# A change to a kernel

A Trainium2 kernel in Tile. Each change is traced through the code before it is run; then its result is given, and at the end why.

## The inputs

From the reference program:

~~~python
D_MODEL = 1024
BATCH = 1
SEQ = 256
DEPTH = 2
N_MIXERS = 4
HEAD_DIM = 64
Q_BLOCK = 128
D_FF = 2816
EPS = 1e-6
NEG = -1e30
FORCE = 1e9
NSA_HQ = 16
NSA_HKV = 4
CMP_BLOCK = 32
CMP_STRIDE = 16
CMP_HIDDEN = 256
SEL_BLOCK = 64
SEL_TOPK = 16
NSA_WINDOW = 512
NSA_IN = NSA_HQ * HEAD_DIM + 6 * NSA_HKV * HEAD_DIM + 3 * NSA_HQ
DIFF_H = 8
DIFF_IN = 3 * DIFF_H * 2 * HEAD_DIM
GDN_H = 8
GDN_DK = 128
GDN_DV = 128
GDN_CONV = 4
GDN_CHUNK = 64
GDN_QKV = GDN_H * (2 * GDN_DK + GDN_DV)
GDN_IN = GDN_QKV + 2 * GDN_H + GDN_H * GDN_DV
SWA_HQ = 16
SWA_HKV = 4
SWA_WINDOW = 128
SWA_IN = (SWA_HQ + 2 * SWA_HKV) * HEAD_DIM
kernel_name = "hybrid_nsa_diff_gdn_swa_macaron"
f32 = jnp.float32
~~~

The reference program's inputs, by name, type and shape:

~~~text
x: float32 [1, 256, 1024]
ffn1_norm: float32 [2, 1024]
ffn1_w_in: float32 [2, 1024, 5632]
ffn1_w_out: float32 [2, 2816, 1024]
mix_norm: float32 [2, 1024]
ffn2_norm: float32 [2, 1024]
ffn2_w_in: float32 [2, 1024, 5632]
ffn2_w_out: float32 [2, 2816, 1024]
nsa_w_in: float32 [1, 1024, 2608]
nsa_w_out: float32 [1, 1024, 1024]
nsa_q_norm: float32 [1, 64]
nsa_k_norm: float32 [1, 3, 64]
nsa_cmp_pos: float32 [1, 2, 32, 64]
nsa_cmp_w1: float32 [1, 2, 2048, 256]
nsa_cmp_w2: float32 [1, 2, 256, 64]
diff_w_in: float32 [1, 1024, 3072]
diff_w_out: float32 [1, 1024, 1024]
diff_q_norm: float32 [1, 64]
diff_k_norm: float32 [1, 64]
diff_lambda: float32 [1, 4, 64]
diff_subln: float32 [1, 128]
gdn_w_in: float32 [0, 1024, 4112]
gdn_w_out: float32 [0, 1024, 1024]
gdn_conv_w: float32 [0, 4, 3072]
gdn_a_log: float32 [0, 8]
gdn_dt_bias: float32 [0, 8]
gdn_o_norm: float32 [0, 128]
swa_w_in: float32 [0, 1024, 1536]
swa_w_out: float32 [0, 1024, 1024]
swa_q_norm: float32 [0, 64]
swa_k_norm: float32 [0, 64]
swa_sinks: float32 [0, 16]
~~~

## The kernel

This version passes the check below. Parts that the changes do not touch are left out, as marked.

~~~python
import math
from contextlib import ExitStack
import numpy as np
import concourse.bass as bass
import concourse.tile as tile
from concourse import mybir
from concourse._compat import with_exitstack
F32 = mybir.dt.float32
F32R = mybir.dt.float32r
I32 = mybir.dt.int32
AF = mybir.ActivationFunctionType
ALU = mybir.AluOpType
AX = mybir.AxisListType
P = 128
D = 1024
S = 256
KT = D // P
FF = 2816
NPAIR = FF // 256
EPS = 1e-6
DH = 64
HQ = 16
# ... lines 23 to 29 stand in the diff
C_R = 896
C_HM = 1152
C_RV = 1160
C_ONE = 1162
C_W = 1164
def _shape_constants():
# ... lines 36 to 40 left out
    slopes = 2.0 ** (-8.0 * np.arange(1, HQ + 1) / HQ)
    n = np.arange(NCMP)
    for tb in range(2):
# ... lines 44 to 55 left out
    return c
class Stream:
    def __init__(self, nc, wp, rb, sb):
        self.nc, self.wp, self.chunks = nc, wp, []
# ... lines 60 to 100 stand in the diff
                 nsa_w_in, nsa_w_out, nsa_q_norm, nsa_k_norm, nsa_cmp_pos, nsa_cmp_w1, nsa_cmp_w2,
                 diff_w_in, diff_w_out, diff_q_norm, diff_k_norm, diff_lambda, diff_subln, consts, out):
    nc = tc.nc
    pool = lambda name, bufs, **kw: ctx.enter_context(tc.tile_pool(name=name, bufs=bufs, **kw))
    cp = pool("cp", 1)
    xp = pool("xp", 1)
    wp = {k: pool("w" + k, 3) for k in ("raw", "hi", "lo")}
    wk = pool("wk", 2)
    bp = pool("bp", 1)
# ... lines 110 to 117 stand in the diff
        return f"{s}_{uid[0]}"
    def t8(name, dt=F32):
        return bp.tile([P, 2048], dt, tag="t8", bufs=5, name=nm(name))
    def t2(name, w=512, dt=F32):
        return wk.tile([P, 512], dt, tag="t2", bufs=8, name=nm(name))[:, :w]
    def t3(name, w=768):
        return wk.tile([P, 768], F32, tag="t3", bufs=3, name=nm(name))[:, :w]
    def tiny(name, w):
        return tp.tile([P, 32], F32, tag="tiny", bufs=24, name=nm(name))[:, :w]
    def halves(ap, n):
        return ap.rearrange("p (a b) -> p a b", a=n)
    x_nat = t8("xnat").rearrange("p (b d) -> p b d", b=2)
    xsrc = x[0].rearrange("(b p) d -> p b d", p=P)
    cst = cp.tile([P, C_W], F32, name="cst")
    rows_a = cp.tile([48, P], F32, name="rows_a")
    rows_b = cp.tile([40, P], F32, name="rows_b")
    gcol = cp.tile([P, 96], F32, name="gcol")
    w2sb = cp.tile([P, 2, 2, DH], F32, name="w2sb")
    lam = cp.tile([P, 256], F32, name="lam")
# ... lines 137 to 140 left out
    ident = cst[:, C_ID:C_ID + P]
    dp = cst[:, C_DP:C_DP + 256]
    biasc = cst[:, C_BC:C_BC + 512].rearrange("p (b h n) -> p b h n", b=2, n=NCMP)
    hmask = cst[:, C_HM:C_HM + 8]
# ... lines 145 to 151 stand in the diff
            o = 0
            for c0, wd in ranges:
# ... lines 154 to 160 stand in the diff
            for c in range(2):
# ... lines 162 to 168 stand in the diff
                src_cols("in", w_in, k0, 4, [(256 * p, 256), (FF + 256 * p, 256)])
            if p:
                src_cols("out", w_out, 2 * (p - 1), 2, [(0, D)])
        src_cols("out", w_out, 2 * (NPAIR - 1), 2, [(0, D)])
    def plan_proj(key, w, ranges, split):
        k0 = 0
        for nk in split:
            src_cols(key, w, k0, nk, ranges)
            k0 += nk
    def plan_op(w, order):
        for half, hg in order:
            src_cols("op%d%d" % (half, hg), w, 4 * hg, 4, [(512 * half, 512)])
    plan_ffn(ffn1_w_in[0], ffn1_w_out[0])
    wi = nsa_w_in[0]
    plan_proj("kc", wi, [(1024, 512)], (4, 4))
# ... lines 184 to 193 stand in the diff
    for key, c0 in (("dk0", 1024), ("dq0", 0), ("dv0", 2048), ("dk1", 1536), ("dq1", 512), ("dv1", 2560)):
# ... lines 195 to 225 stand in the diff
    posT = gcol[:, 56:88].rearrange("p (v i) -> p v i", v=2)
    def make_lambda():
        lpr = t2("lpr", 128)
        for c in range(2):
            nc.vector.tensor_tensor(lpr[:, c * DH:(c + 1) * DH], lam[:, 2 * c * DH:(2 * c + 1) * DH],
                                    lam[:, (2 * c + 1) * DH:(2 * c + 2) * DH], op=ALU.mult)
        lsum = tiny("lsum", 2)
        nc.vector.tensor_reduce(lsum, halves(lpr, 2), axis=AX.X, op=ALU.add)
        lexp = tiny("lexp", 2)
        nc.scalar.activation(lexp, lsum, AF.Exp)
        nc.vector.scalar_tensor_tensor(nlam, lexp[:, 1:2], -lam_init, lexp[:, 0:1], op0=ALU.add, op1=ALU.subtract)
    def rsqrt(v, n, out=None, np_=P):
        h, y, a = tiny("rh", n)[:np_], out if out is not None else tiny("ry", n)[:np_], tiny("ra", n)[:np_]
        nc.vector.tensor_scalar(h, v, -0.5, None, op0=ALU.mult)
        nc.vector.tensor_scalar(a.bitcast(I32), v.bitcast(I32), 1, None, op0=ALU.logical_shift_right)
        nc.vector.tensor_scalar(y.bitcast(I32), a.bitcast(I32), -1, 0x5F3759DF, op0=ALU.mult, op1=ALU.add)
        for _ in range(3):
# ... lines 243 to 246 left out
    class Norm:
        def __init__(self, g0):
            self.g0 = g0
            self.hi = xp.tile([P, KT, S], F32R, tag="xhi", name=nm("xhi"))
            self.lo = xp.tile([P, KT, S], F32R, tag="xlo", name=nm("xlo"))
# ... lines 252 to 265 left out
        def rms(self, ps):
            for tb in range(2):
                for c in range(2):
                    nc.tensor.matmul(ps[:, 2 * tb:2 * tb + 2], self.acc[:, c * S + tb * P:c * S + (tb + 1) * P], ones,
                                     start=(tb == 0 and c == 0), stop=c == 1, skip_group_check=True)
            v = tiny("v", 2)
            nc.vector.tensor_scalar(v, halves(ps[:, 0:4], 2)[:, :, 0], 1.0 / D, EPS, op0=ALU.mult, op1=ALU.add)
            self.r = xp.tile([P, 2], F32, tag="rcol", bufs=2, name=nm("rcol"))
            rsqrt(v, 2, self.r)
        def bcast(self, pb):
            for tb in range(2):
                nc.tensor.matmul(pb[:, tb * P:(tb + 1) * P], self.r[:, tb:tb + 1].to_broadcast([P, P]), ident,
                                 start=tb == 0, stop=True, skip_group_check=True)
            self.rb = xp.tile([P, S], F32, tag="rb", bufs=1, name=nm("rb"))
            nc.vector.tensor_copy(self.rb, pb[:, :S])
    def mm3(ps, wh, wl, xh, xl, start, stop):
        nc.tensor.matmul(ps, wh, xh, start=start, stop=False, skip_group_check=True)
        nc.tensor.matmul(ps, wh, xl, start=False, stop=False, skip_group_check=True)
        nc.tensor.matmul(ps, wl, xh, start=False, stop=stop, skip_group_check=True)
    def residual_bank(b, scale, nxt):
        xb = xT[:, 2 * b:2 * b + 2, :].rearrange("p k t -> p (k t)")
        nc.vector.scalar_tensor_tensor(xb, B[b], scale, xb, op0=ALU.mult, op1=ALU.add)
        nxt.bank(b)
    def ffn(nrm, nxt_g, last=False, first=False):
        hbuf = {}
        xn = None
        def stage1(p):
            gs = [B[4 + 2 * (p % 2)], B[5 + 2 * (p % 2)]]
            for half in range(2):
                hi, lo = W.next("in")
                hv = hi.rearrange("p (k c f) -> p k c f", k=4, c=2)
                lv = lo.rearrange("p (k c f) -> p k c f", k=4, c=2)
                for kk in range(4):
                    k = half * 4 + kk
                    for j in range(2):
# ... lines 301 to 310 stand in the diff
            sh = [t2("sh"), t2("sh")]
            for j in range(2):
                nc.vector.tensor_tensor(halves(ab[j], 2), halves(gs[j], 2), nrm.rb[:, None, :].to_broadcast([P, 2, S]), op=ALU.mult)
            for j in range(2):
# ... lines 315 to 317 left out
            for j in range(2):
                nc.scalar.copy(hh[:, j, :], sh[j][:, S:])
            for j in range(2):
                nc.vector.tensor_tensor(hl[:, j, :], sh[j][:, S:], hh[:, j, :].bitcast(F32), op=ALU.subtract)
            hbuf[p] = (hh, hl)
        def stage2(p, nxt=None):
            hh, hl = hbuf.pop(p)
            hi, lo = W.next("out")
            hv = hi.rearrange("p (j d) -> p j d", j=2)
            lv = lo.rearrange("p (j d) -> p j d", j=2)
            end = p == NPAIR - 1
            if last:
                for tb in range(2):
                    for ch in range(2):
                        yb = B[2 * tb + ch]
                        for j in range(2):
                            mm3(yb, hh[:, j, tb * P:(tb + 1) * P], hl[:, j, tb * P:(tb + 1) * P],
                                hv[:, j, ch * 512:(ch + 1) * 512], lv[:, j, ch * 512:(ch + 1) * 512],
                                p == 0 and j == 0, end and j == 1)
                        if end:
                            yo = t2("yo")
                            nc.vector.scalar_tensor_tensor(yo, yb, 0.5, xn[:, tb, ch * 512:(ch + 1) * 512],
                                                           op0=ALU.mult, op1=ALU.add)
                            nc.sync.dma_start(out[0, tb * P:(tb + 1) * P, ch * 512:(ch + 1) * 512], yo)
                return
            for d in range(KT):
                for j in range(2):
                    mm3(B[d // 2][:, (d % 2) * S:(d % 2 + 1) * S], hv[:, j, d * P:(d + 1) * P], lv[:, j, d * P:(d + 1) * P],
                        hh[:, j, :], hl[:, j, :], p == 0 and j == 0 and d % 2 == 0, end and j == 1)
                if end and d % 2:
# ... lines 348 to 358 stand in the diff
            if p == 0 and first:
# ... lines 360 to 367 stand in the diff
        nxt = Norm(nxt_g)
        stage2(NPAIR - 1, nxt)
        return nxt
    def proj(key, nrm, segs, split):
        tot = sum(sg[1] for sg in segs[0])
        k = 0
        for nk in split:
            hi, lo = W.next(key)
            hv = hi[:, :nk * tot].rearrange("p (k f) -> p k f", k=nk)
            lv = lo[:, :nk * tot].rearrange("p (k f) -> p k f", k=nk)
            for kk in range(nk):
                for tb in range(2):
                    o = 0
                    for ps, w, opens in segs[tb]:
                        mm3(ps, nrm.hi[:, k, tb * P:(tb + 1) * P], nrm.lo[:, k, tb * P:(tb + 1) * P],
                            hv[:, kk, o:o + w], lv[:, kk, o:o + w], k == 0 and opens, k == KT - 1)
                        o += w
                yield k
                k += 1
    def full(b):
        return [[(B[b], 512, True)], [(B[b + 1], 512, True)]]
    def qk_norm(b, nrm, r2, outs):
        ss = tiny("ss", 16)
        for tb in range(2):
# ... lines 392 to 395 left out
        for tb in range(2):
# ... lines 397 to 399 left out
        for tb in range(2):
# ... lines 401 to 405 left out
        nc.vector.tensor_tensor(r2, nrm.r, nrm.r, op=ALU.mult)
        nc.vector.tensor_scalar(r2, r2, 1.0 / DH, None, op0=ALU.mult)
        return r2
    def bias_tile(slope):
        b = wk.tile([P, 256], F32, tag="bias", bufs=3, name=nm("bias"))
        nc.gpsimd.tensor_scalar(b, dp, slope, None, op0=ALU.mult)
        return b
    def score_exp(ps, bias, p, mn, sm):
        nc.vector.tensor_tensor_reduce(p, ps, bias, 1.0, 3e38, op0=ALU.add, op1=ALU.min, accum_out=mn)
        nc.scalar.activation(p, p, AF.Exp, bias=mn, scale=-1.0, accum_out=sm)
    def out_proj(half, hg, oh, ol, nxt, scale):
        hi, lo = W.next("op%d%d" % (half, hg))
# ... lines 418 to 427 left out
        for _ in gen:
            pass
    class Fill:
        def __init__(self, gen):
            self.gen, self.live = gen, True
        def __call__(self, n=1):
            while self.live and n > 0:
                try:
                    next(self.gen)
# ... lines 437 to 439 left out
    def head_loop(n, qk, chain, tr, pv, fill, counts, mid=None):
        qk(0)
        chain(0)
        if mid:
            mid(0)
        for i in range(n):
            tr(i)
# ... lines 447 to 460 stand in the diff
        kcn = t8("kcn").rearrange("p (b h c d) -> p b h c d", b=2, h=8, c=2)
# ... lines 462 to 480 stand in the diff
        kn = [t2("kn"), t2("kn")]
        qk_norm(6, nrm, r2, kn)
        kd = t8("kd").rearrange("p (b h c d) -> p b h c d", b=2, h=8, c=2)
        for tb in range(2):
            nc.scalar.copy(kd[:, tb], halves(kn[tb], 8).unsqueeze(2).to_broadcast([P, 8, 2, DH]))
        kTh = t8("kTh", F32R).rearrange("p (h c s) -> p h c s", h=HKV, c=2)
        kTl = t8("kTl", F32R).rearrange("p (h c s) -> p h c s", h=HKV, c=2)
        def k_t(br, tb):
            pt = B[2 + tb]
            for h in range(HKV):
                nc.tensor.transpose(pt[:, h * P:(h + 1) * P], kd[:, tb, br * HKV + h].rearrange("p c d -> p (c d)"), ident)
            dst = kTh[:, :, br, tb * P:(tb + 1) * P]
            nc.scalar.activation(dst, halves(pt, HKV), AF.Copy, scale=gk[:, 1 + br:2 + br])
            nc.vector.scalar_tensor_tensor(kTl[:, :, br, tb * P:(tb + 1) * P], halves(pt, HKV), gk[:, 1 + br:2 + br],
                                           dst.bitcast(F32), op0=ALU.mult, op1=ALU.subtract)
        for k in proj("q0", nrm, full(0), (4, 4)):
            if k >= 4:
                k_t((k - 4) // 2, k % 2)
        def q_norm(b, dst):
            qn = [t2("qn"), t2("qn")]
            qk_norm(b, nrm, r2, qn)
            qhl = dst.rearrange("p (b h c d) -> p b h c d", b=2, h=8, c=2)
            for tb in range(2):
                t = qhl[:, tb]
                nc.scalar.copy(t[:, :, 0, :], halves(qn[tb], 8))
                nc.vector.tensor_tensor(t[:, :, 1, :], halves(qn[tb], 8), t[:, :, 0, :].bitcast(F32), op=ALU.subtract)
            return qhl
        qT = bp.tile([P, HQ, S], F32R, tag="qT", bufs=1, name=nm("qT"))
        def q_t(qhl, g, tb, hh, pt):
            for h in range(4):
                nc.tensor.transpose(pt[:, h * P:(h + 1) * P],
                                    qhl[:, tb, hh * 4 + h].rearrange("p c d -> p (c d)").bitcast(F32), ident)
            h0 = g * 8 + hh * 4
# ... lines 514 to 533 stand in the diff
        vb = []
        o = t8("o").rearrange("p (b f) -> p b f", b=2)
        oh = t8("oh", F32R).rearrange("p (k t) -> p k t", k=KT)
        ol = t8("ol", F32R).rearrange("p (k t) -> p k t", k=KT)
        oc_ = []
        def gates():
            nc.vector.tensor_scalar(gate, gate, 1.0, None, op0=ALU.add)
            nc.vector.reciprocal(gate, gate)
            for tb in range(2):
                nc.vector.tensor_scalar(fcg[:, tb, :], gv[:, tb, :, 0], rowv[:, tb:tb + 1], None, op0=ALU.mult)
        def mlp():
            for kv in range(2):
                for half in range(2):
                    raw, _ = W.next("w1")
                    wv = halves(raw, 8)
# ... lines 549 to 560 stand in the diff
            nc.vector.tensor_tensor(hg, hg, hx, op=ALU.mult)
            nc.scalar.activation(hg, hg, AF.Tanh)
# ... lines 563 to 569 stand in the diff
                                     w2sb[:, kv, c, :], start=c == 0, stop=c == 1, skip_group_check=True)
            cc, ck = t2("cc", 192), t2("ck", 128)
            nc.vector.tensor_copy(cc[:DH, :P], pc[:DH])
            css = tiny("css", 1)[:DH]
            nc.scalar.activation(cc[:DH, P:], cc[:DH, :DH], AF.Square, accum_out=css)
            cv = tiny("cv", 1)[:DH]
            nc.vector.tensor_scalar(cv, css, 1.0 / DH, EPS, op0=ALU.mult, op1=ALU.add)
            cr = rsqrt(cv, 1, np_=DH)
            for c in range(2):
                nc.vector.tensor_scalar(ck[:DH, c * DH:(c + 1) * DH], cc[:DH, :DH], cr[:, 0:1], None, op0=ALU.mult)
            yield
            pk = B[2]
            nc.tensor.transpose(pk[:, :DH], ck[:DH], ident[:DH, :DH])
            for g in range(2):
                nc.tensor.matmul(pk[:, (1 + g) * DH:(2 + g) * DH], cst[:DH, C_R + g * P:C_R + (g + 1) * P], cc[:DH, DH:P],
                                 start=True, stop=True, skip_group_check=True)
            kv_ = halves(pk[:, :DH], HKV)
# ... lines 587 to 589 left out
            vt_ = bp.tile([P, 2, 8, DH], F32, tag="kc2", bufs=2, name=nm("vb"))
# ... lines 591 to 595 left out
        def cmp_group(g):
            pes, fs = [], []
            for tb in range(2):
                ps = B[tb]
                for h in range(8):
                    nc.tensor.matmul(ps[:, h * 32:(h + 1) * 32], qT[:, 8 * g + h, tb * P:(tb + 1) * P],
                                     kcT[:, 2 * g + h // 4].rearrange("p c n -> p (c n)"), start=True, stop=True, skip_group_check=True)
            yield
            for tb in range(2):
                pv_ = B[tb][:, :256].rearrange("p (h c n) -> p h c n", h=8, c=2)
                sc = t2("csc", 128)
                sv = halves(sc, 8)
                nc.vector.tensor_tensor(sv, pv_[:, :, 0, :], biasc[:, tb, 8 * g:8 * g + 8, :], op=ALU.add)
                nc.vector.tensor_tensor(sv, pv_[:, :, 1, :], sv, op=ALU.add)
                mn = tiny("cmn", 8)
                nc.vector.tensor_reduce(mn, sv, axis=AX.X, op=ALU.min)
                nc.vector.tensor_tensor(sv, mn.unsqueeze(2).to_broadcast([P, 8, NCMP]), sv, op=ALU.subtract)
                pe = t2("cpe", 128)
                nc.scalar.activation(pe, sc, AF.Exp)
                sm = tiny("csm", 8)
                nc.vector.tensor_reduce(sm, halves(pe, 8), axis=AX.X, op=ALU.add)
                f = tiny("cf", 8)
                nc.vector.reciprocal(f, sm)
                nc.vector.tensor_tensor(f, f, fcg[:, tb, 8 * g:8 * g + 8], op=ALU.mult)
                pes.append(pe)
                fs.append(f)
                yield
            for tb in range(2):
                nc.tensor.transpose(B[tb][:, 256:384], pes[tb], ident)
                pcT = t2("pcT", 128)
                nc.scalar.copy(pcT, B[tb][:, 256:384])
                pes[tb] = pcT
            yield
            for tb in range(2):
                nc.tensor.matmul(B[tb], pes[tb], vb[g].rearrange("p h d -> p (h d)"), start=True, stop=True)
# ... lines 631 to 673 stand in the diff
            mn, sm = tiny("mn", 4), tiny("sm", 4)
            d["sm"] = sm
            for br in range(2):
                sl = slice(br * P, (br + 1) * P)
                score_exp(B[4][:, sl], d["bias"][:, P:], p[:, sl], mn[:, br:br + 1], sm[:, br:br + 1])
            for br in range(2):
                sl = slice(256 + br * 256, 512 + br * 256)
                score_exp(B[5][:, br * 256:(br + 1) * 256], d["bias"], p[:, sl], mn[:, 2 + br:3 + br], sm[:, 2 + br:3 + br])
        def tr(i):
            p = st[i]["p"]
            a, b = B[6], B[(7, 3)[i % 2]]
            for c in range(4):
                nc.tensor.transpose(a[:, c * P:(c + 1) * P], p[:, 256 + c * P:256 + (c + 1) * P], ident)
            for c in range(2):
                nc.tensor.transpose(b[:, c * P:(c + 1) * P], p[:, c * P:(c + 1) * P], ident)
            pT = st[i]["pT"] = t3("pT")
            nc.scalar.copy(pT[:, 256:], a)
            nc.vector.tensor_copy(pT[:, :256], b[:, :256])
        def pv(i):
            d = st.pop(i)
# ... lines 694 to 696 left out
            for br in range(2):
                v0 = br * 256 + kvh * DH
                nc.tensor.matmul(b[:, br * DH:(br + 1) * DH], pT[:, br * P:(br + 1) * P], vn[:, 0, v0:v0 + DH], start=True, stop=True,
                                 skip_group_check=True)
                for sb in range(2):
                    c = 256 + br * 256 + sb * P
                    nc.tensor.matmul(b[:, P + br * DH:P + (br + 1) * DH], pT[:, c:c + P], vn[:, sb, v0:v0 + DH],
                                     start=sb == 0, stop=sb == 1, skip_group_check=True)
            f = tiny("f", 4)
            nc.vector.reciprocal(f, sm)
            nc.vector.tensor_tensor(halves(f, 2), halves(f, 2), gv[:, :, i, 1:3], op=ALU.mult)
            tmp = t2("ot", 256)
            nc.vector.tensor_tensor(halves(tmp, 4), halves(b, 4), f.unsqueeze(2).to_broadcast([P, 4, DH]), op=ALU.mult)
# ... lines 710 to 721 stand in the diff
        run(out_proj(1, 1, oh, ol, nxt, 1.0))
        return nxt
    def diff(nrm, nxt_g):
# ... lines 725 to 729 left out
        def k_t(n, g, tb, pt):
            for c in range(4):
                nc.tensor.transpose(pt[:, c * P:(c + 1) * P], n[tb][:, c * P:(c + 1) * P], ident)
            nc.scalar.activation(kT[:, g * 4:g * 4 + 4, tb * P:(tb + 1) * P], halves(pt, 4), AF.Copy, scale=gk[:, 3:4])
        def q_t(n, g, tb, pt):
            for c in range(4):
                nc.tensor.transpose(pt[:, c * P:(c + 1) * P], n[tb][:, c * P:(c + 1) * P], ident)
            nc.scalar.copy(qT[:, g * 4:g * 4 + 4, tb * P:(tb + 1) * P], halves(pt, 4))
        def v_ev(g, b):
            for tb in range(2):
                nc.scalar.activation(vt[:, tb, g * 512:(g + 1) * 512], B[b + tb], AF.Copy, scale=nrm.r[:, tb:tb + 1])
        def normed(b, name):
            n = [t2(name), t2(name)]
# ... lines 743 to 750 stand in the diff
        for k in proj("dq0", nrm, full(6), (4, 4)):
            if k >= 6:
                k_t(kn, 0, k - 6, B[2 + k - 6])
        qn = normed(6, "qn")
        for k in proj("dv0", nrm, full(0), (4, 4)):
            if k >= 6:
                q_t(qn, 0, k - 6, B[2 + k - 6])
        v_ev(0, 0)
        ob = {}
        def sub_a(j):
            b = B[7]
            raw = ob[j] = t2("oraw")
            nc.vector.tensor_copy(raw, b)
        def sub_b(j, pt):
            raw = ob.pop(j)
            sq = t2("dsq")
            nc.scalar.activation(sq, raw, AF.Square)
# ... lines 768 to 777 left out
            dst = oh[:, 2 * j:2 * j + 2, :].rearrange("p h t -> p (h t)")
# ... lines 779 to 781 left out
            yield
        def filler():
            for _ in proj("dk1", nrm, full(2), (4, 4)):
                yield
            kn = normed(2, "kn")
            for k in proj("dq1", nrm, full(0), (4, 4)):
                if k >= 6:
                    k_t(kn, 1, k - 6, B[2 + k - 6])
                yield
            qn = normed(0, "qn")
            for k in proj("dv1", nrm, full(2), (4, 4)):
                if k >= 6:
                    q_t(qn, 1, k - 6, B[k - 6])
                yield
            v_ev(1, 2)
            yield from sub_b(0, B[0])
            yield from sub_b(1, B[1])
# ... lines 799 to 806 stand in the diff
                nc.tensor.matmul(B[4 + c][:, P:P + S], qT[pr, h, P:S], kT[pr, h, :], start=True, stop=True, skip_group_check=True)
            st[h] = dict(bias=bias)
        def chain(h):
            d = st[h]
            p = d["p"] = t3("p")
            mn, sm = tiny("mn", 4), tiny("sm", 4)
            d["sm"] = sm
            for c in range(2):
                sl = slice(c * P, (c + 1) * P)
                score_exp(B[4 + c][:, :P], d["bias"][:, P:], p[:, sl], mn[:, c:c + 1], sm[:, c:c + 1])
                sl = slice(256 + c * 256, 512 + c * 256)
                score_exp(B[4 + c][:, P:P + S], d["bias"], p[:, sl], mn[:, 2 + c:3 + c], sm[:, 2 + c:3 + c])
        def mid(h):
            d = st[h]
            p = d["p"]
            f = tiny("f", 4)
# ... lines 823 to 825 left out
            for tb in range(2):
                o0, w = (0, P) if tb == 0 else (256, S)
                nc.vector.tensor_scalar(p[:, o0 + w:o0 + 2 * w], p[:, o0 + w:o0 + 2 * w], f[:, 2 * tb + 1:2 * tb + 2], None,
                                        op0=ALU.mult)
                nc.vector.scalar_tensor_tensor(p[:, o0:o0 + w], p[:, o0:o0 + w], f[:, 2 * tb:2 * tb + 1],
                                               p[:, o0 + w:o0 + 2 * w], op0=ALU.mult, op1=ALU.add)
        def tr(h):
            p = st[h]["p"]
            for i, c in enumerate((0, 256, 256 + P)):
                nc.tensor.transpose(B[6][:, i * P:(i + 1) * P], p[:, c:c + P], ident)
            aT = st[h]["aT"] = t2("aT", 384)
            nc.scalar.copy(aT, B[6][:, :384])
        def pv(h):
            aT = st.pop(h)["aT"]
            vs = slice(h * P, (h + 1) * P)
            a = (h % 2) * 256
            nc.tensor.matmul(B[7][:, a:a + P], aT[:, :P], vt[:, 0, vs], start=True, stop=True, skip_group_check=True)
            for sb in range(2):
                nc.tensor.matmul(B[7][:, a + P:a + 2 * P], aT[:, (1 + sb) * P:(2 + sb) * P], vt[:, sb, vs],
                                 start=sb == 0, stop=sb == 1, skip_group_check=True)
# ... lines 846 to 852 stand in the diff
        nxt = Norm(nxt_g)
# ... lines 854 to 860 stand in the diff
    for b in range(4):
        for kk in range(2):
            for tb in range(2):
                nc.tensor.transpose(B[b][:, kk * S + tb * P:kk * S + (tb + 1) * P],
# ... lines 865 to 872 stand in the diff
    nrm = ffn(nrm, 24)
    nrm = diff(nrm, 40)
    ffn(nrm, None, last=True)
_INS = ["x", "ffn1_norm", "ffn1_w_in", "ffn1_w_out", "mix_norm", "ffn2_norm", "ffn2_w_in", "ffn2_w_out",
        "nsa_w_in", "nsa_w_out", "nsa_q_norm", "nsa_k_norm", "nsa_cmp_pos", "nsa_cmp_w1", "nsa_cmp_w2",
        "diff_w_in", "diff_w_out", "diff_q_norm", "diff_k_norm", "diff_lambda", "diff_subln"]
_OUTS = [((1, S, D), "float32")]
def kernel(**inputs):
    import concourse.bacc as _bacc
    from concourse.bass_utils import run_bass_kernel_spmd as _run
    nc = _bacc.Bacc("TRN2", target_bir_lowering=False, num_devices=1)
    arrays, args = {}, []
    data = {name: np.ascontiguousarray(inputs[name]) for name in _INS}
    data["consts"] = _shape_constants()
    for name, a in data.items():
        arrays[f"in_{name}_dram"] = a
        args.append(nc.dram_tensor(f"in_{name}_dram", a.shape, mybir.dt.from_np(a.dtype), kind="ExternalInput").ap())
    for i, (shape, dtype) in enumerate(_OUTS):
        args.append(nc.dram_tensor(f"out_{i}_dram", shape, mybir.dt.from_np(np.dtype(dtype)), kind="ExternalOutput").ap())
# ... lines 892 to 895 left out
~~~

## The check

Each version is built for the chip and then run in the instruction-level simulator with its race detector on. The run must end, and the outputs must be finite and agree with the reference within bounds. A version can fail by a data race, a semaphore race, a deadlock, NaN or inf, wrong values, a read of memory that it has not written, or a refusal by the build. The simulator fills memory that was never written with NaN and refuses most reads of bytes that still belong to an earlier tile. Tile gives a tile its slot at its first write; tiles of one tag take their slots in the order in which the code first writes them, while other ready work may be reordered; a deadlock over slots is found when the kernel is built.

## Change 1, to the kernel above

~~~diff
--- before.py
+++ after.py
@@ -23,7 +23,6 @@
 HKV = 4
 NCMP = 16
 BIG = 1e35
-MANUAL = True
 C_ID = 0
 C_DP = 128
 C_BC = 384
@@ -60,41 +59,55 @@
         self.rb, self.ahead = rb, sb - 1
         self.raw, self.split = {}, {}
         self.nl = self.ns = self.i = 0
+        self.done = 0
+        self.eager = True
+        self.pool = 0
     def _load(self):
         i = self.nl
         raw = self.wp["raw"].tile([P, 2048], F32, tag="raw", name=f"raw{i}")
         self.chunks[i][2](raw)
         self.raw[i] = raw
         self.nl += 1
-    def _split(self):
+    def _piece(self, step):
         i = self.ns
-        _, w, _, pieces = self.chunks[i]
-        raw = self.raw.pop(i)
-        if pieces:
-            hi = self.wp["hi"].tile([P, 2048], F32R, tag="hi", name=f"whi{i}")
-            lo = self.wp["lo"].tile([P, 2048], F32R, tag="lo", name=f"wlo{i}")
-            step = w // pieces
-            for c in range(0, w, step):
-                sl = slice(c, c + step)
-                self.nc.scalar.copy(hi[:, sl], raw[:, sl])
-                self.nc.vector.tensor_tensor(lo[:, sl], raw[:, sl], hi[:, sl].bitcast(F32), op=ALU.subtract)
-            self.split[i] = (hi, lo)
+        _, w, _, split = self.chunks[i]
+        raw = self.raw[i]
+        if split:
+            if self.done == 0:
+                self.split[i] = (self.wp["hi"].tile([P, 2048], F32R, tag="hi", name=f"whi{i}"),
+                                 self.wp["lo"].tile([P, 2048], F32R, tag="lo", name=f"wlo{i}"))
+            hi, lo = self.split[i]
+            a, b = self.done, min(w, self.done + step)
+            self.nc.scalar.copy(hi[:, a:b], raw[:, a:b])
+            m = b - int((b - a) * self.pool) // 64 * 64
+            self.nc.vector.tensor_tensor(lo[:, a:m], raw[:, a:m], hi[:, a:m].bitcast(F32), op=ALU.subtract)
+            if m < b:
+                self.nc.gpsimd.tensor_tensor(lo[:, m:b], raw[:, m:b], hi[:, m:b].bitcast(F32), op=ALU.subtract)
+            self.done = b
         else:
             self.split[i] = (raw, None)
-        self.ns += 1
-    def prefetch(self):
-        n = len(self.chunks)
-        while True:
-            while self.nl < min(n, self.ns + self.rb):
-                self._load()
-            if self.ns >= min(n, self.i + self.ahead):
-                return
-            self._split()
+            self.done = w
+        if self.done == w:
+            self.raw.pop(i)
+            self.ns += 1
+            self.done = 0
+        self.loads()
+    def loads(self):
+        while self.nl < min(len(self.chunks), self.ns + self.rb):
+            self._load()
+    def pump(self, n=1, step=2048):
+        self.loads()
+        while n > 0 and self.ns < min(len(self.chunks), self.i + self.ahead):
+            self._piece(step)
+            n -= 1
     def next(self, key):
         i = self.i
         assert self.chunks[i][0] == key, (self.chunks[i][0], key)
+        while self.ns <= i:
+            self._piece(2048)
         self.i += 1
-        self.prefetch()
+        if self.eager:
+            self.pump(99)
         return self.split.pop(i)
 @with_exitstack
 def trunk_kernel(ctx, tc, x, ffn1_norm, ffn1_w_in, ffn1_w_out, mix_norm, ffn2_norm, ffn2_w_in, ffn2_w_out,
@@ -110,8 +123,7 @@
     tp = pool("tp", 2)
     pp = pool("pp", 1, space=bass.MemoryType.PSUM)
     B = [pp.tile([P, 512], F32, name=f"bank{i}") for i in range(8)]
-    if MANUAL:
-        ctx.enter_context(tc.manual_schedule())
+    ctx.enter_context(tc.manual_schedule())
     uid = [0]
     def nm(s):
         uid[0] += 1
@@ -145,7 +157,7 @@
     rowv = cst[:, C_RV:C_RV + 2]
     ones = cp.tile([P, 2], F32, name="ones")
     W = Stream(nc, wp, 3, 3)
-    def src_cols(key, w, k0, nk, ranges, pieces=1):
+    def src_cols(key, w, k0, nk, ranges):
         tot = sum(r[1] for r in ranges)
         def fn(raw):
             v = raw[:, :nk * tot].rearrange("p (k f) -> p k f", k=nk)
@@ -154,7 +166,7 @@
                 nc.sync.dma_start(v[:, :, o:o + wd],
                                   w[k0 * P:(k0 + nk) * P, c0:c0 + wd].rearrange("(k p) f -> p k f", p=P))
                 o += wd
-        W.chunks.append((key, nk * tot, fn, pieces))
+        W.chunks.append((key, nk * tot, fn, True))
     def src_w1(kv, i0):
         def fn(raw):
             v = raw.rearrange("p (i f) -> p i f", i=8)
@@ -162,7 +174,7 @@
                 r0 = (16 * c + i0) * DH
                 nc.sync.dma_start(v[c * DH:(c + 1) * DH],
                                   nsa_cmp_w1[0, kv, r0:r0 + 8 * DH, :].rearrange("(i d) f -> d i f", d=DH))
-        W.chunks.append(("w1", 2048, fn, 0))
+        W.chunks.append(("w1", 2048, fn, False))
     def plan_ffn(w_in, w_out):
         for p in range(NPAIR):
             for k0 in (0, 4):
@@ -184,10 +196,10 @@
     plan_proj("k", wi, [(1536, 256), (2048, 256)], (4, 4))
     plan_proj("q0", wi, [(0, 512)], (4, 4))
     plan_proj("v", wi, [(1792, 256), (2304, 304)], (3, 3, 2))
-    plan_proj("q1", wi, [(512, 512)], (4, 4))
     for kv in range(2):
         src_w1(kv, 0)
         src_w1(kv, 8)
+    plan_proj("q1", wi, [(512, 512)], (4, 4))
     plan_op(nsa_w_out[0], ((0, 0), (1, 0), (0, 1), (1, 1)))
     plan_ffn(ffn2_w_in[0], ffn2_w_out[0])
     plan_ffn(ffn1_w_in[1], ffn1_w_out[1])
@@ -195,31 +207,31 @@
         plan_proj(key, diff_w_in[0], [(c0, 512)], (4, 4))
     plan_op(diff_w_out[0], ((0, 0), (1, 0), (0, 1), (1, 1)))
     plan_ffn(ffn2_w_in[1], ffn2_w_out[1])
-    nc.sync.dma_start(rows_a[0:16, :], ffn1_norm.rearrange("l (k p) -> (l k) p", p=P))
-    nc.sync.dma_start(cst[:, :P], consts[:, :P])
     nc.sync.dma_start(x_nat[:, :, :512], xsrc[:, :, :512])
+    nc.scalar.dma_start(rows_a[0:16, :], ffn1_norm.rearrange("l (k p) -> (l k) p", p=P))
+    nc.scalar.dma_start(cst[:, :P], consts[:, :P])
     nc.sync.dma_start(x_nat[:, :, 512:], xsrc[:, :, 512:])
     nc.vector.memset(ones, 1.0)
     for i, g in enumerate((mix_norm, ffn2_norm)):
-        nc.scalar.dma_start(rows_a[16 + 16 * i:32 + 16 * i, :], g.rearrange("l (k p) -> (l k) p", p=P))
+        nc.gpsimd.dma_start(rows_a[16 + 16 * i:32 + 16 * i, :], g.rearrange("l (k p) -> (l k) p", p=P))
     xT = xp.tile([P, KT, S], F32, name="xT")
     def setup_late():
-        nc.scalar.dma_start(cst[:, P:], consts[:, P:])
+        nc.gpsimd.dma_start(cst[:, P:], consts[:, P:])
         for c in range(2):
             cs = slice(c * DH, (c + 1) * DH)
-            nc.scalar.dma_start(rows_b[0:1, cs], nsa_q_norm)
-            nc.scalar.dma_start(rows_b[1:4, cs], nsa_k_norm[0])
-            nc.scalar.dma_start(rows_b[4:5, cs], diff_q_norm)
-            nc.scalar.dma_start(rows_b[5:6, cs], diff_k_norm)
+            nc.gpsimd.dma_start(rows_b[0:1, cs], nsa_q_norm)
+            nc.gpsimd.dma_start(rows_b[1:4, cs], nsa_k_norm[0])
+            nc.gpsimd.dma_start(rows_b[4:5, cs], diff_q_norm)
+            nc.gpsimd.dma_start(rows_b[5:6, cs], diff_k_norm)
             for kv in range(2):
-                nc.scalar.dma_start(rows_b[8 + 16 * kv:24 + 16 * kv, cs], nsa_cmp_pos[0, kv, 16 * c:16 * c + 16, :])
-        nc.scalar.dma_start(rows_b[6:7, :], diff_subln)
-        nc.scalar.dma_start(rows_b[7:8, :], diff_subln)
-        nc.scalar.dma_start(w2sb, nsa_cmp_w2[0].rearrange("v (c p) d -> p v c d", p=P))
-        nc.scalar.dma_start(lam, bass.AP(tensor=diff_lambda.tensor, offset=diff_lambda.offset, ap=[[0, P], [1, 256]]))
+                nc.gpsimd.dma_start(rows_b[8 + 16 * kv:24 + 16 * kv, cs], nsa_cmp_pos[0, kv, 16 * c:16 * c + 16, :])
+        nc.gpsimd.dma_start(rows_b[6:7, :], diff_subln)
+        nc.gpsimd.dma_start(rows_b[7:8, :], diff_subln)
+        nc.gpsimd.dma_start(w2sb, nsa_cmp_w2[0].rearrange("v (c p) d -> p v c d", p=P))
+        nc.gpsimd.dma_start(lam, bass.AP(tensor=diff_lambda.tensor, offset=diff_lambda.offset, ap=[[0, P], [1, 256]]))
     def setup_late2():
-        nc.tensor.transpose(B[0][:, :40], rows_b, ident[:40, :40])
-        nc.vector.tensor_copy(gcol[:, 48:88], B[0][:, :40])
+        nc.tensor.transpose(B[1][:, :40], rows_b, ident[:40, :40])
+        nc.vector.tensor_copy(gcol[:, 48:88], B[1][:, :40])
         nc.vector.tensor_scalar(gk[:, :3], gcol[:, 49:52], gcol[:, 48:49], -0.125, op0=ALU.mult, op1=ALU.mult)
         nc.vector.tensor_scalar(gk[:, 3:4], gcol[:, 53:54], gcol[:, 52:53], -0.125, op0=ALU.mult, op1=ALU.mult)
         nc.vector.tensor_scalar(gsub, gcol[:, 54:55], 1.0 - lam_init, None, op0=ALU.mult)
@@ -301,10 +313,13 @@
                         for c in range(2):
                             mm3(gs[j][:, c * S:(c + 1) * S], hv[:, kk, c, j * P:(j + 1) * P], lv[:, kk, c, j * P:(j + 1) * P],
                                 nrm.hi[:, k, :], nrm.lo[:, k, :], k == 0 and c == 0, k == KT - 1)
-                if p == 0 and half == 0:
-                    nrm.rms(B[0])
-            if p == 0:
-                nrm.bcast(B[1])
+                    if p == 0 and k == 6:
+                        nrm.rms(B[0])
+                    if p == 1 and k == 1:
+                        nrm.bcast(B[1])
+                        evac(0)
+        def evac(p):
+            gs = [B[4 + 2 * (p % 2)], B[5 + 2 * (p % 2)]]
             hh = halves(t2("hh", 512, F32R), 2)
             hl = halves(t2("hl", 512, F32R), 2)
             ab = [t2("ab"), t2("ab")]
@@ -348,11 +363,13 @@
                     residual_bank(d // 2, 0.5, nxt)
         for p in range(NPAIR):
             stage1(p)
+            if p:
+                evac(p)
             if p == 0 and last:
                 xn = t8("xn").rearrange("p (b d) -> p b d", b=2)
                 for tb in range(2):
                     for ch in range(2):
-                        pt = B[2 * tb + ch]
+                        pt = B[2 + ch]
                         for kk in range(4):
                             nc.tensor.transpose(pt[:, kk * P:(kk + 1) * P], xT[:, ch * 4 + kk, tb * P:(tb + 1) * P], ident)
                         nc.scalar.copy(xn[:, tb, ch * 512:(ch + 1) * 512], pt)
@@ -360,8 +377,6 @@
                 setup_late()
             if p:
                 stage2(p - 1)
-            if p == 3 and first:
-                pass
         if last:
             stage2(NPAIR - 1)
             return None
@@ -447,14 +462,18 @@
             if i + 1 < n:
                 qk(i + 1)
                 chain(i + 1)
+            W.pump(1, 1024)
             fill(counts[i])
+            W.pump(1, 1024)
             if mid and i + 1 < n:
                 mid(i + 1)
             pv(i)
+    NSA_FILL = [3, 3, 3, 4, 4, 5, 5, 1, 1, 2, 2, 2, 2, 2, 2, 2]
     def nsa(nrm, nxt_g):
         for k in proj("kc", nrm, full(4), (4, 4)):
-            if k == 3:
-                nrm.rms(B[6])
+            if k == 5:
+                nrm.rms(B[0])
+            if k == 6:
                 setup_late2()
         r = nrm.r
         r2 = r2_of(nrm)
@@ -462,19 +481,21 @@
         for tb in range(2):
             nc.scalar.activation(kcn[:, tb], halves(B[4 + tb], 8).unsqueeze(2).to_broadcast([P, 8, 2, DH]), AF.Copy,
                                  scale=r[:, tb:tb + 1])
-        kc2 = [bp.tile([P, HKV, 272], F32, tag="kc2", bufs=2, name=nm("kc2")) for _ in range(2)]
+        kc2 = [bp.tile([P, 16, 65], F32, tag="kc2", bufs=2, name=nm("kc2")) for _ in range(2)]
+        for kv in range(2):
+            nc.gpsimd.tensor_copy(kc2[kv][:, :, 64], posT[:, kv, :])
+            nc.gpsimd.memset(kc2[kv][DH:, :, :64].rearrange("p l (h n) -> p l h n", h=HKV)[:, :, :, 15], 0.0)
         def kc_t(kv, tb):
-            pt = B[2 + (2 * kv + tb) % 2]
+            pt = B[2 + tb]
             for h in range(HKV):
                 nc.tensor.transpose(pt[:, h * P:(h + 1) * P], kcn[:, tb, kv * HKV + h].rearrange("p c d -> p (c d)"), ident)
-            for c in range(2):
-                ps = slice(c * DH, (c + 1) * DH)
-                o0 = tb * P + (16 if c == 0 else 0)
-                nc.vector.tensor_tensor(kc2[kv][ps, :, o0:o0 + P].rearrange("p h (n l) -> p h n l", l=16),
-                                        pt[ps].rearrange("p (h n l) -> p h n l", h=HKV, l=16),
-                                        posT[ps, kv, None, None, :].to_broadcast([DH, HKV, 8, 16]), op=ALU.add)
-        for kv in range(2):
-            nc.gpsimd.memset(kc2[kv][DH:, :, 256:272], 0.0)
+            dst = kc2[kv][:, :, :64].rearrange("p l (h n) -> p h n l", h=HKV)
+            src = pt.rearrange("p (h n l) -> p h n l", h=HKV, l=16)
+            nc.scalar.copy(dst[:DH, :, tb * 8:tb * 8 + 8], src[:DH])
+            if tb:
+                nc.vector.tensor_copy(dst[DH:, :, 7:15], src[DH:])
+            else:
+                nc.vector.tensor_copy(dst[DH:, :, 0:7], src[DH:, :, 1:8])
         for k in proj("k", nrm, full(6), (4, 4)):
             if k >= 4:
                 kc_t((k - 4) // 2, k % 2)
@@ -514,20 +535,20 @@
             (nc.scalar.copy if hh else nc.vector.tensor_copy)(qT[:, h0:h0 + 4, tb * P:(tb + 1) * P], halves(pt, 4))
         qhl0 = q_norm(0, t8("qhl", F32R))
         vsegs = [[(B[2][:, 0:256], 256, True), (B[3][:, 0:304], 304, True)],
-                 [(B[2][:, 256:512], 256, False), (B[4][:, 0:304], 304, True)]]
+                 [(B[2][:, 256:512], 256, False), (B[7][:, 0:304], 304, True)]]
         for k in proj("v", nrm, vsegs, (3, 3, 2)):
             if k >= 4:
                 j = k - 4
-                q_t(qhl0, 0, j % 2, j // 2, B[(5, 6, 7, 0)[j]])
+                q_t(qhl0, 0, j % 2, j // 2, B[(4, 5, 6, 0)[j]])
         vn = bp.tile([P, 2, 512], F32, tag="vn", name=nm("vn"))
         gate = bp.tile([P, 2, 48], F32, tag="gate", name=nm("gate"))
         nr = tiny("nr", 2)
         nc.vector.tensor_scalar(nr, r, -1.0, None, op0=ALU.mult)
         for tb in range(2):
-            nc.scalar.activation(gate[:, tb, :], B[3 + tb][:, 256:304], AF.Exp, scale=nr[:, tb:tb + 1])
+            nc.scalar.activation(gate[:, tb, :], B[3 + 4 * tb][:, 256:304], AF.Exp, scale=nr[:, tb:tb + 1])
         for tb in range(2):
             nc.scalar.activation(vn[:, tb, 0:256], B[2][:, tb * 256:(tb + 1) * 256], AF.Copy, scale=r[:, tb:tb + 1])
-            nc.scalar.activation(vn[:, tb, 256:512], B[3 + tb][:, 0:256], AF.Copy, scale=r[:, tb:tb + 1])
+            nc.scalar.activation(vn[:, tb, 256:512], B[3 + 4 * tb][:, 0:256], AF.Copy, scale=r[:, tb:tb + 1])
         gv = gate.rearrange("p b (h c) -> p b h c", c=3)
         fcg = bp.tile([P, 2, HQ], F32, tag="fcg", name=nm("fcg"))
         kcT = bp.tile([P, HKV, 2, NCMP], F32R, tag="kcT", name=nm("kcT"))
@@ -549,12 +570,15 @@
                     for c in range(2):
                         for ii in range(8):
                             i = half * 8 + ii
-                            nc.tensor.matmul(B[2][:, (kv * 2 + c) * DH:(kv * 2 + c + 1) * DH], wv[:, ii, c * P:(c + 1) * P],
-                                             kc2[kv][:, :, 16 + i:16 + i + 241:16],
+                            nc.tensor.matmul(B[2][:, (kv * 2 + c) * 65:(kv * 2 + c + 1) * 65], wv[:, ii, c * P:(c + 1) * P],
+                                             kc2[kv][:, i, :],
                                              start=(kv == 0 and i == 0 and c == 0), stop=i == 15, skip_group_check=True)
                         yield
             hx, hg = t2("hx", 256), t2("hg", 256)
-            nc.vector.tensor_copy(hx, B[2][:, :256])
+            hb = tiny("hb", 4)
+            h65 = B[2][:, :260].rearrange("p (c n) -> p c n", n=65)
+            nc.scalar.copy(hb, h65[:, :, 64])
+            nc.vector.tensor_tensor(halves(hx, 4), h65[:, :, :64], hb.unsqueeze(2).to_broadcast([P, 4, 64]), op=ALU.add)
             nc.vector.tensor_tensor(hg, hx, hx, op=ALU.mult)
             c0 = math.sqrt(2.0 / math.pi)
             nc.vector.tensor_scalar(hg, hg, c0 * 0.044715, c0, op0=ALU.mult, op1=ALU.add)
@@ -563,7 +587,7 @@
             nc.vector.tensor_scalar(hg, hg, 1.0, 0.5, op0=ALU.add, op1=ALU.mult)
             nc.vector.tensor_tensor(hx, hx, hg, op=ALU.mult)
             yield
-            pc = B[2][:, 256:384]
+            pc = B[2][:, 320:448]
             for kv in range(2):
                 for c in range(2):
                     nc.tensor.matmul(pc[:DH, kv * DH:(kv + 1) * DH], hx[:, (kv * 2 + c) * DH:(kv * 2 + c + 1) * DH],
@@ -631,43 +655,56 @@
                 nc.vector.tensor_tensor(halves(oc_[0][:, tb, g * 512:(g + 1) * 512], 8), halves(B[tb], 8),
                                         fs[tb].unsqueeze(2).to_broadcast([P, 8, DH]), op=ALU.mult)
                 yield
+        def o_add(hp):
+            cs = slice(hp * P, (hp + 1) * P)
+            nc.gpsimd.tensor_tensor(o[:, :, cs], o[:, :, cs], oc_[0][:, :, cs], op=ALU.add)
         def o_pair(hp, pt):
             cs = slice(hp * P, (hp + 1) * P)
-            nc.gpsimd.tensor_tensor(o[:, :, cs], o[:, :, cs], oc_[0][:, :, cs], op=ALU.add)
             for tb in range(2):
                 nc.tensor.transpose(pt[:, tb * P:(tb + 1) * P], o[:, tb, cs], ident)
             nc.scalar.copy(oh[:, hp, :], pt[:, :S])
             nc.vector.tensor_tensor(ol[:, hp, :], pt[:, :S], oh[:, hp, :].bitcast(F32), op=ALU.subtract)
         def filler():
             gates()
-            for _ in proj("q1", nrm, full(0), (4, 4)):
-                yield
-            qhl1 = q_norm(0, xp.tile([P, 2048], F32R, tag="xlo", name=nm("qhl")))
             m = mlp()
-            for _ in range(3):
+            for _ in range(8):
                 next(m)
                 yield
+            pq = proj("q1", nrm, full(0), (4, 4))
+            for k in pq:
+                if k in (2, 5):
+                    yield
+                    next(m)
+                yield
+            oc_.append(xp.tile([P, 2048], F32, tag="xhi", name=nm("oc")).rearrange("p (b f) -> p b f", b=2))
+            qhl1 = q_norm(0, xp.tile([P, 2048], F32R, tag="xlo", name=nm("qhl")))
+            next(m)
+            yield
+            yield from cmp_group(0)
             for j in range(4):
                 q_t(qhl1, 1, j % 2, j // 2, B[j % 2])
                 if j % 2:
                     yield
-            yield from m
-            oc_.append(xp.tile([P, 2048], F32, tag="xhi", name=nm("oc")).rearrange("p (b f) -> p b f", b=2))
-            yield from cmp_group(0)
-            yield from cmp_group(1)
+            for n, _ in enumerate(cmp_group(1)):
+                if n == 3:
+                    for hp in range(4):
+                        o_add(hp)
+                yield
             for hp in range(4):
                 o_pair(hp, B[2])
                 yield
             yield from out_proj(0, 0, oh, ol, None, 1.0)
         st = {}
+        biases = [bias_tile(2.0 ** (-(i + 1) / 2.0)) for i in range(2)]
         def qk(i):
             kvh = i // 4
-            bias = bias_tile(2.0 ** (-(i + 1) / 2.0))
             for n, kk in enumerate((kTh, kTl)):
                 nc.tensor.matmul(halves(B[4][:, :256], 2), qT[:, i, 0:P], kk[:, kvh, :, 0:P], start=n == 0, stop=n == 1)
             for n, kk in enumerate((kTh, kTl)):
                 nc.tensor.matmul(halves(B[5], 2), qT[:, i, P:S], kk[:, kvh], start=n == 0, stop=n == 1)
-            st[i] = dict(bias=bias)
+            st[i] = dict(bias=biases.pop(0))
+            if i + 2 < HQ:
+                biases.append(bias_tile(2.0 ** (-(i + 3) / 2.0)))
         def chain(i):
             d = st[i]
             p = d["p"] = t3("p")
@@ -710,12 +747,16 @@
             tv = tmp.rearrange("p (b c d) -> p b c d", b=2, c=2)
             nc.gpsimd.tensor_tensor(o[:, :, i * DH:(i + 1) * DH], tv[:, :, 0], tv[:, :, 1], op=ALU.add)
         fill = Fill(filler())
-        head_loop(HQ, qk, chain, tr, pv, fill, [2] * HQ)
+        W.eager = False
+        head_loop(HQ, qk, chain, tr, pv, fill, NSA_FILL)
+        W.eager = True
         fill(1000)
         for hp in range(4, 6):
+            o_add(hp)
             o_pair(hp, B[6 + hp % 2])
         run(out_proj(1, 0, oh, ol, None, 1.0))
         for hp in range(6, 8):
+            o_add(hp)
             o_pair(hp, B[6 + hp % 2])
         nxt = Norm(nxt_g)
         run(out_proj(0, 1, oh, ol, nxt, 1.0))
@@ -743,8 +784,9 @@
             qk_norm(b, nrm, r2, n)
             return n
         for k in proj("dk0", nrm, full(4), (4, 4)):
-            if k == 3:
-                nrm.rms(B[6])
+            if k == 5:
+                nrm.rms(B[0])
+            if k == 6:
                 make_lambda()
         r2 = r2_of(nrm)
         kn = normed(4, "kn")
@@ -799,8 +841,11 @@
             yield from out_proj(0, 0, oh, ol, None, 1.0)
             yield from out_proj(1, 0, oh, ol, None, 1.0)
         st = {}
+        biases = [bias_tile(2.0 ** (-(h + 1))) for h in range(2)]
         def qk(h):
-            bias = bias_tile(2.0 ** (-(h + 1)))
+            bias = biases.pop(0)
+            if h + 2 < 8:
+                biases.append(bias_tile(2.0 ** (-(h + 3))))
             for c in range(2):
                 pr = slice(c * DH, (c + 1) * DH)
                 nc.tensor.matmul(B[4 + c][:, :P], qT[pr, h, 0:P], kT[pr, h, 0:P], start=True, stop=True, skip_group_check=True)
@@ -846,7 +891,9 @@
             if h % 2:
                 sub_a(h // 2)
         fill = Fill(filler())
+        W.eager = False
         head_loop(8, qk, chain, tr, pv, fill, [8, 8, 8, 2, 4, 3, 3, 0], mid)
+        W.eager = True
         run(sub_b(2, B[4]))
         fill(1000)
         run(sub_b(3, B[5]))
@@ -854,7 +901,7 @@
         run(out_proj(0, 1, oh, ol, nxt, 1.0))
         run(out_proj(1, 1, oh, ol, nxt, 1.0))
         return nxt
-    W.prefetch()
+    W.loads()
     nc.tensor.transpose(B[4][:, :16], rows_a[:16, :], ident[:16, :16])
     nc.vector.tensor_copy(gcol[:, :16], B[4][:, :16])
     nrm = Norm(0)
@@ -865,8 +912,12 @@
                                     x_nat[:, tb, (2 * b + kk) * P:(2 * b + kk + 1) * P], ident)
         nc.vector.tensor_copy(xT[:, 2 * b:2 * b + 2, :].rearrange("p k t -> p (k t)"), B[b])
         nrm.bank(b)
+        if b:
+            W.pump(1, 512)
+    W.pump(1, 512)
+    W.pump(99, 1024)
     nc.tensor.transpose(B[4][:, :48], rows_a, ident[:48, :48])
-    nc.vector.tensor_copy(gcol[:, :48], B[4][:, :48])
+    nc.vector.tensor_copy(gcol[:, 16:48], B[4][:, 16:48])
     nrm = ffn(nrm, 16, first=True)
     nrm = nsa(nrm, 32)
     nrm = ffn(nrm, 8)
~~~

### Trace

**1. Inventory, in diff order.**
- `MANUAL` goes and `manual_schedule()` becomes unconditional.
- `Stream` splits by `_piece`, `pump` and `loads`; tags raw/hi/lo, 3 slots each.
- `src_cols` and `src_w1` carry a flag. The w1 chunks move ahead of q1.
- Start-up DMAs change queue. `setup_late2` uses B[1].
- FFN: `rms` at k=6, `bcast` and `evac(0)` inside stage1(1); `xn` uses B[2], B[3].
- `head_loop` pumps, with the `NSA_FILL` counts.
- NSA: `kc2` becomes [P,16,65] with a position column; the v projection's second half sits in B[7]; the mlp writes 4×65 columns of B[2]; `o_add` is separated; the filler is reordered.
- `bias_tile` runs two heads ahead (tag bias, 3 slots).
- Diff: `rms` to B[0], pumps. Start: pumps, and the `gcol` copy covers 16:48 only.

**2. Piece arithmetic.** With `pool = 0`, `m = b`, so the empty GpSimd range is skipped by `if m < b`. Chunk 0 at the start: b=1,2,3 give 0:512, 512:1024, 1024:1536, and the fourth pump gives 1536:2048, so ns=1. `pump(99,1024)` splits chunk 1 in two and stops at ns=2. A v chunk has w=1680: 0:1680 in one piece through `min(w, ...)`. A half-split chunk is finished by `while self.ns <= i` before it is popped. No gap remains.

**3. Can a hi/lo slot be wanted by code that precedes its last reader?** `pump` requires ns < i+2, so the highest chunk is i+1 and its third predecessor is i-2. Chunk i-1 is the last handed out, and chunk i-2's matmuls were emitted before that hand-out. The condition on `self.i + self.ahead` closes this.

**4. Raw slots around w1.** Call the w1 chunks j..j+3. They stay in raw until the mlp reads them, although ns passes them at once. After the last v chunk, i=j, ns=j+2, nl=j+5: the loads of j+3 and j+4 await the readers of j and j+1. These sit on the sync queue, which carries only weight loads here. Does an ACT or DVE split get stuck behind them? The split of j+4 needs ns=j+4 < i+2, thus i≥j+3, and by then j+1's matmuls are emitted. The split of j+5 needs i≥j+4, after j+2's matmuls. A forced split in `next` comes later still. No cycle appears.

**5. Start-up data.** `rows_a[0:16]` and the identity come before the first transpose; `gcol[:, :16]` is copied from it, and 16:48 later from the full transpose. `rows_b` rows 0..39 are all loaded. `setup_late2` runs at k=6 of kc; the matmuls there hold B[4], B[5], while `rms` uses B[0]. `posT` is written before `kc2` copies it.

**6. FFN.** stage1(0) fills B[4], B[5]; stage1(1) fills B[6], B[7]. At p=1, k=1, `bcast` writes `rb` from the `r` made at p=0, k=6, and `evac(0)` reads B[4], B[5]. `evac(1)` then precedes stage2(0). t2 tiles: six per evac, of which hh and hl survive. Two survivors plus six make 8, equal to `bufs=8`. With last=True, `xn` reads B[2] and B[3] before stage2(0) opens them.

**7. kc2 layout.** Lower half: block n, position l, from tb*8 to tb*8+8, covers n 0..15. Upper half needs block n+1: tb=0 sends source 1..7 to 0..6; tb=1 sends 0..7 to 7..14; n=15 is zeroed. Column 64 holds the positions. Every element is written. Copy shapes are [64,4,8,16] and [64,4,7,16] on both sides. Linearity lets column 64's product serve as the bias. Column 15 now gains the upper-half position term; 256 tokens give only 15 blocks of 32 at stride 16, and its mask lies in unprinted constant lines.

**8. mlp in B[2].** 4×65=260 columns fit in 512. The single start clears the bank's bits; the other three column groups overwrite first and then add, as the Trainium skill's PSUM page describes. `pc` at 320:448 opens after hx is read. `h65` takes one PSUM input plus the SBUF `hb`, which is legal on VectorE.

**9. v banks.** q_t now uses B[4], B[5], B[6], B[0]; v uses B[2], B[3], B[7]. `3 + 4*tb` gives 3 and 7 in both gate and vn. B[0] was read by `q_norm(0, ...)` before q_t.

**10. Filler timing: does head 8 find its qT?** Yields:
- mlp: 1–8.
- q1: 9–18, with the extra yields at k=2 and k=5.
- 19 follows the final `next(m)`.
- `cmp_group(0)`: 1+2+1+2, so 20–25.
- q_t pairs: 26 and 27.

The sums of `NSA_FILL` are 3, 6, 9, 13, 17, 22, 27. `qk(8)` is emitted in iteration 7, after fill 6 reached exactly 27. All four q_t calls are then issued.

**11. Is `o_add(0..3)` early?** `cmp_group(1)` yields are 28–33, and n=3 is 31. Sums continue 28, 29, 31, so it runs in fill 9, after pv(0..8). Heads 0..7 are in `o`, and oc group 0 was written by yield 25. Groups 4..7 are added after `fill(1000)`, all before `Norm(nxt_g)` reuses xhi and xlo.

**12. Third `next(m)`.** Two printed yields follow the first eight, and the third resumption must meet another yield or Python raises inside the generator. The tail of `mlp` is left out, so this is undecided. The reuse of xhi and xlo follows q1's end, so its readers are complete in code order.

**13. t2 across yields.** cc and ck now survive over one `ot` and q_norm's two qn. That is five tiles plus unprinted temporaries, of 8. hx and hg span one `ot`. `r2` is allocated in unprinted lines, so its longer life cannot be counted.

**14. Biases.** At `qk(i)`, i, i+1 and i+2 are live. Tile i+2 takes the slot of i-1, whose chain was already emitted. Slopes -(i+3)/2 and -(h+3) match the indices. The chunk order w1×4, q1×2, op matches the filler's calls.

**15. Forecast.** No printed line gives a failure. The riskiest access is `qk(8)` reading qT, closed by the sum 27 in `NSA_FILL`. The leftover doubt lies in unprinted lines: the tail of `mlp`, the temporaries of qk_norm and the home of r2. A pass is expected.

Verdict before the run: it passes the check (chance of passing: 82 in 100).

### Result

The version passed the check.

## Why change 1 passed

A near version read memory that it had not written, or went out of bounds:

~~~text
RuntimeError: Attempt to read data for sbuf tensor o_121_2731 (id: 268) accessed memory that's potentially conflicting with
  - kcn_90_2337 (line 132, id: 220)
~~~

From that version to this one:

~~~diff
--- before.py
+++ after.py
@@ -686,7 +686,9 @@
                 if j % 2:
                     yield
-            for hp in range(4):
-                o_add(hp)
-            yield from cmp_group(1)
+            for n, _ in enumerate(cmp_group(1)):
+                if n == 3:
+                    for hp in range(4):
+                        o_add(hp)
+                yield
             for hp in range(4):
                 o_pair(hp, B[2])
~~~

The easiest place to break is `o_add(3)` inside `filler()`. It reads `o[:, :, 384:512]`, which is heads 6 and 7, and `pv(i)` writes each head only after `fill(counts[i])` in the same trip of `head_loop`.

Counting yields, `cmp_group(0)` and the q_t pairs end at 27. The first seven entries of `NSA_FILL` also sum to 27. In the near version the next resumption, yield 28, ran `o_add(0)` to `o_add(3)`. It belongs to `fill(counts[7])`, when only `pv(0)` to `pv(6)` had been emitted. Head 7's columns of `o` were unwritten.

`o` and `kcn` both come from tag `t8`, and by the message the unwritten bytes still belonged to `kcn`. The message names this pair, `o_121_2731` and `kcn_90_2337`. That the read is `o_add(3)` on head 7 is likely, since the message gives no columns.

Here `if n == 3` holds the adds back to the resumption that ends in yield 31. The sums continue 28, 29, 31, so it falls in `fill(counts[9])`, after `pv(0)` to `pv(8)`. Heads 0 to 7 are then written, and `oc_[0]` columns 0:512 have been filled by yield 25. The deciding rule, that the simulator refuses most reads of bytes that still belong to an earlier tile, is the stated check and the message's.

On a chip. No chip run of this version is shown, and a pass in the simulator leaves that open.

The trace in hindsight. The forecast was right. Step 11 decided it: the adds run in fill 9, after `pv(0..8)`. Its yield numbers recount correctly, as do the 27 of step 10 and the prefix sums. Step 15 nevertheless names `qk(8)` as the riskiest access, while the near run broke at `o_add`.

Step 13 is false in "hx and hg span one `ot`": only `hx` does, because `hg` is last read by `nc.vector.tensor_tensor(hx, hx, hg, op=ALU.mult)`, before the yield.

Steps 7, 12 and 13 rested partly on left-out lines: the mask, the tail of `mlp`, the temporaries and `r2`. The pass settles that the third `next(m)` meets a yield, that the tile counts suffice and that the values stay within bounds.

To carry over. When work moves inside a filler generator that a loop resumes by counts, add up the yields against the counts and check that every tile slice it reads was written earlier in the emitted code; a slice that the current trip writes only after its fill is not yet written.
